# A change to a kernel

A Trainium2 kernel in Tile. Each change is traced through the code before it is run; then its result is given, and at the end why.

## The inputs

From the reference program:

~~~python
D_MODEL = 1024
BATCH = 1
SEQ = 1024
DEPTH = 1
CTX_LEN = 256
GRID_W = 64
N_HEADS = 8
QK_NOPE_DIM = 128
QK_ROPE_DIM = 64
V_HEAD_DIM = 128
Q_RANK = 384
KV_RANK = 256
ROPE_AXIS_DIM = QK_ROPE_DIM // 2
ROPE_BASE = 10000.0
Q_BLOCK = 128
S5_WIDTH = D_MODEL // 2
S5_GROUP = 16
S5_GROUPS = S5_WIDTH // S5_GROUP
S5_STATE = 64
S5_DT_MIN = 1e-3
S5_DT_MAX = 1e-1
PEER_HEADS = 8
PEER_N_KEYS = 128
PEER_EXPERTS = PEER_N_KEYS * PEER_N_KEYS
PEER_TOPK = 16
PEER_QUERY_DIM = 256
PEER_HALF = PEER_QUERY_DIM // 2
TOKEN_BLOCK = 128
IN_SPLIT_POINTS = (Q_RANK, Q_RANK + KV_RANK, Q_RANK + KV_RANK + QK_ROPE_DIM, Q_RANK + KV_RANK + QK_ROPE_DIM + S5_WIDTH, Q_RANK + KV_RANK + QK_ROPE_DIM + S5_WIDTH + D_MODEL)
IN_WIDTH = Q_RANK + KV_RANK + QK_ROPE_DIM + S5_WIDTH + 2 * D_MODEL
DEEPNORM_ALPHA = (2.0 * DEPTH) ** 0.25
DEEPNORM_BETA = (8.0 * DEPTH) ** -0.25
LN_EPS = 1e-6
N_MOD = 6
kernel_name = 'hybrid_mla_s5_peer_dit_block'
~~~

The reference program's inputs, by name, type and shape:

~~~text
x: float32 [1, 1024, 1024]
c: float32 [1, 1024]
ctx: float32 [1, 256, 1024]
c_ctx: float32 [1024]
w_mod: float32 [1, 1024, 6144]
b_mod: float32 [1, 6144]
w_in: float32 [1, 1024, 3264]
q_norm_g: float32 [1, 384]
kv_norm_g: float32 [1, 256]
w_uq: float32 [1, 384, 1536]
w_ukv: float32 [1, 256, 2048]
s5_a_re: float32 [1, 2, 32, 64]
s5_a_im: float32 [1, 2, 32, 64]
s5_log_dt: float32 [1, 2, 32]
s5_b_re: float32 [1, 2, 32, 64, 16]
s5_b_im: float32 [1, 2, 32, 64, 16]
s5_c_re: float32 [1, 2, 32, 16, 64]
s5_c_im: float32 [1, 2, 32, 16, 64]
s5_d: float32 [1, 512]
w_glu: float32 [1, 512, 2048]
w_out: float32 [1, 1024, 1024]
ln1_g: float32 [1, 1024]
ln1_b: float32 [1, 1024]
peer_wq: float32 [1, 1024, 2048]
peer_keys: float32 [1, 8, 2, 128, 128]
peer_u: float32 [1, 16384, 1024]
peer_v: float32 [1, 16384, 1024]
ln2_g: float32 [1, 1024]
ln2_b: float32 [1, 1024]
~~~

## The kernel

This version passes the check below. Parts that the changes do not touch are left out, as marked.

~~~python
import math
from contextlib import ExitStack
import concourse.bass as bass
import concourse.tile as tile
from concourse import mybir
from concourse._compat import with_exitstack
F32 = mybir.dt.float32
F32R = mybir.dt.float32r
I32 = mybir.dt.int32
U32 = mybir.dt.uint32
AF = mybir.ActivationFunctionType
ALU = mybir.AluOpType
AX = mybir.AxisListType
PSUM = bass.MemoryType.PSUM
MUL, ADD, SUB = ALU.mult, ALU.add, ALU.subtract
D = 1024
NL = 8
NT = 10
KEYS = 1280
EXPERTS = 16384
EPS = 1e-6
ALPHA = 2.0 ** 0.25
SCALE = 192.0 ** -0.5
GC1 = 0.044715
GC2 = math.sqrt(2.0 / math.pi)
# ... lines 26 to 42 stand in the diff
    nc = tc.nc
    V, S, PE, GP, SY = nc.vector, nc.scalar, nc.tensor, nc.gpsimd, nc.sync
    def dump(name, ap):
        if dbg and name in dbg:
            SY.dma_start(dbg[name], ap)
    def pool(name, bufs=1, side=None, space=None):
        kw = {"name": name, "bufs": bufs}
        if side:
            kw["side"] = side
# ... lines 52 to 57 stand in the diff
        if flip[0]:
            if scale is None:
                S.copy(o, i)
            else:
                S.activation(o, i, func=AF.Copy, scale=scale)
        elif scale is None:
            V.tensor_copy(o, i)
        else:
            V.tensor_scalar(o, i, scale, None, op0=MUL)
# ... lines 67 to 76 stand in the diff
    v_d = tc.dram_tile([8, 128, NT, 128], F32, name="v_d")
    sg_d = tc.dram_tile([NL, 128, 4, 128], F32, name="sg_d")
    mod_d = tc.dram_tile([4, D], F32, name="mod_d")
    us_d = tc.dram_tile([4, 128, 8, 192], F32, name="us_d")
    kd_d = [tc.dram_tile([240, 64], F32, name="kd_d%d" % q) for q in range(8)]
# ... lines 82 to 89 stand in the diff
        v = P.tile(n, F32, tag="rs_v" + u, name="rs_v")
        V.tensor_scalar(v, var, mul, eps, op0=MUL, op1=ADD)
        y = P.tile(n, F32, tag="rs_y" + u, name="rs_y")
        t = P.tile(n, F32, tag="rs_t" + u, name="rs_t")
        V.tensor_scalar(y.bitcast(I32), v.bitcast(I32), 1, None, op0=ALU.logical_shift_right)
        V.tensor_scalar(y.bitcast(I32), y.bitcast(I32), -1, 0x5F3759DF, op0=MUL, op1=ADD)
        for _ in range(3):
# ... lines 97 to 104 left out
    def normalize(xs, u="", P=None):
        n = len(xs)
        P = P or cols
        u += str(n) if n > 1 else ""
        mv = P.tile([128, n, 2], F32, tag="bn_a" + u, name="bn_a")
        for j, x in enumerate(xs):
            st = P.tile([128, 2, 6], F32, tag="bn_s" + u, name="bn_s")
            for i in range(2):
                V.bn_stats(st[:, i, :], x[:, i * 512:(i + 1) * 512])
            V.bn_aggr(mv[:, j, :], st)
# ... lines 115 to 119 left out
    def transpose8(x, put, tag="tp"):
        for h in range(2):
            pt = bank(tag, "tp", (128, 4, 128))
            for j in range(4):
                k = 4 * h + j
                PE.transpose(pt[:, j, :], x[:, k * 128:(k + 1) * 128], eye)
            put(h, pt)
    kpe_h = const.tile([128, KEYS], F32R, tag="kpe_h", name="kpe_h")
    kpe_l = const.tile([64, KEYS], F32R, tag="kpe_l", name="kpe_l")
    sil = const.tile([128, 8, 2], F32, tag="sil", name="sil")
    qng = const.tile([128, 3], F32, tag="qng", name="qng")
    W = pool("W")
    last = [None]
    def wload(src, shape):
# ... lines 134 to 139 left out
        flat = " ".join(names)
        v = t[:, 0:n] if len(shape) == 2 else t[:, 0:n].rearrange(f"p ({flat}) -> p {flat}", **dims)
        last[0] = SY.dma_start(v, src)
# ... lines 143 to 146 left out
    psum = pool("psum", space=PSUM)
    def bank(tag, name, shape=(128, 512)):
        return psum.tile(list(shape), F32, tag=tag, bufs={"tp": 1, "S": 3}.get(tag, 2), name=name)
    def split(hi, lo, x):
        S.copy(hi, x)
        V.tensor_tensor(lo, x, hi.bitcast(F32), op=SUB)
# ... lines 153 to 160 left out
    S.activation(sil, ccT, func=AF.Tanh, scale=0.5)
    V.scalar_tensor_tensor(sil, sil, 1.0, ccT, op0=ADD, op1=MUL)
    V.tensor_scalar(sil, sil, 0.5, None, op0=MUL)
    def c32(tag, p=None):
        return (p or s5).tile([128, 32], F32, tag=tag, name=tag)
    are, aim, ldt = c32("are"), c32("aim"), c32("ldt")
# ... lines 167 to 202 left out
    def project(n):
# ... lines 204 to 212 left out
        def put(h, pt, hm=hm, cond=cond):
# ... lines 214 to 240 left out
        V.tensor_scalar(kf, kr, 1.4426950408889634, MAGIC, op0=MUL, op1=ADD)
        V.tensor_scalar(kf, kf, MAGIC, None, op0=SUB)
        V.scalar_tensor_tensor(kr, kf, -0.693359375, kr, op0=MUL, op1=ADD)
        V.scalar_tensor_tensor(kr, kf, 2.12194440e-4, kr, op0=MUL, op1=ADD)
        V.tensor_scalar(kf, kf, 127.0, None, op0=ADD)
        V.tensor_copy(ki, kf)
        V.tensor_scalar(ki, ki, 23, None, op0=ALU.logical_shift_left)
# ... lines 248 to 251 left out
        V.tensor_tensor(o, pw2, ki.bitcast(F32), op=MUL)
    dtt, mag, ang = c32("dtt"), c32("mag"), c32("ang")
    exp_of(dtt, ldt)
    V.tensor_tensor(mag, are, dtt, op=MUL)
    exp_of(mag, mag)
    V.tensor_tensor(ang, aim, dtt, op=MUL)
    V.tensor_scalar(kf, ang, 1.0 / (2 * math.pi), MAGIC, op0=MUL, op1=ADD)
    V.tensor_scalar(kf, kf, MAGIC, None, op0=SUB)
# ... lines 260 to 263 left out
    S.activation(usn, ang, func=AF.Sin)
    S.activation(ucs, ang, func=AF.Sin, scale=0.5)
    V.tensor_tensor(ucs, ucs, ucs, op=MUL)
# ... lines 267 to 281 left out
        V.tensor_tensor(sq[0], r, r, op=MUL)
        V.tensor_tensor(sq[1], i, i, op=MUL)
        V.tensor_tensor(sq[2], r, i, op=MUL)
        V.tensor_tensor(r, sq[0], sq[1], op=SUB)
        V.tensor_tensor(i, sq[2], sq[2], op=ADD)
    for _ in range(3):
        csquare(u8r, u8i)
        V.tensor_tensor(r8, r8, r8, op=MUL)
# ... lines 290 to 318 left out
    V.tensor_tensor(den, are, are, op=MUL)
    V.tensor_tensor(t1, aim, aim, op=MUL)
    V.tensor_tensor(den, den, t1, op=ADD)
    V.reciprocal(den, den)
    V.tensor_scalar(am1, pwr[:, 1, :], -1.0, None, op0=ADD)
    V.tensor_tensor(fr, am1, are, op=MUL)
    V.tensor_tensor(t1, pwi[:, 1, :], aim, op=MUL)
    V.tensor_tensor(fr, fr, t1, op=ADD)
    V.tensor_tensor(fr, fr, den, op=MUL)
    V.tensor_tensor(fi, pwi[:, 1, :], are, op=MUL)
    V.tensor_tensor(t1, am1, aim, op=MUL)
    V.tensor_tensor(fi, fi, t1, op=SUB)
    V.tensor_tensor(fi, fi, den, op=MUL)
# ... lines 332 to 349 left out
    def s5_build(q):
# ... lines 351 to 358 left out
        V.tensor_tensor(Er, pr4, br4, op=MUL)
        V.tensor_tensor(Et, pi4, bi4, op=MUL)
        V.tensor_tensor(Er, Er, Et, op=SUB)
        V.tensor_tensor(Ei, pr4, bi4, op=MUL)
        V.tensor_tensor(Et, pi4, br4, op=MUL)
        V.tensor_tensor(Ei, Ei, Et, op=ADD)
        ks = s5.tile([128, 3, 64], F32, tag="ks", name="ks")
        for d, cols_ in ((0, ((0, 0), (64, 7))), (64, ((0, 0),))):
            rows = slice(d, d + 64)
            ps = bank("tp", "pk")
# ... lines 369 to 388 left out
        for i, E in ((0, Er), (1, Ei)):
            pp = bank("tp", "pp", (128, 4, 128))
# ... lines 391 to 400 left out
        GP.tensor_tensor(Rr, pr4, cr4, op=MUL)
        GP.tensor_tensor(Et8, pi4, cn4, op=MUL)
        GP.tensor_tensor(Rr, Rr, Et8, op=ADD)
        GP.tensor_tensor(Ri, pr4, cn4, op=MUL)
        GP.tensor_tensor(Et8, pi4, cr4, op=MUL)
        GP.tensor_tensor(Ri, Ri, Et8, op=SUB)
# ... lines 407 to 423 left out
    def s5_states(q, t):
        t["st"] = []
        for i in range(2):
            Pm = t["P"][i]
            st = s5.tile([128, 4, 160], F32, tag="st%d" % i, bufs=2, name="st")
# ... lines 429 to 436 left out
    def s5_out(q, t):
        g0 = 4 * q
        phr, phi = t["ph"]
        sr, si = t["st"]
        T, Rm = t["T"], t["R"]
# ... lines 442 to 445 left out
        gi = s5.tile([128, 4, 160], F32, tag="gi", bufs=2, name="gi")
        S.copy(dec, r8[:, g0:g0 + 4].unsqueeze(2).to_broadcast([128, 4, 160]))
        S.copy(dec[:, :, 0:1], zero4)
        V.tensor_tensor(w1t, sr, phr, op=MUL)
        V.tensor_tensor(w2t, si, phi, op=MUL)
        V.tensor_tensor(gr, w1t, w2t, op=ADD)
        V.tensor_tensor(w1t, si, phr, op=MUL)
        V.tensor_tensor(w2t, sr, phi, op=MUL)
        V.tensor_tensor(gi, w1t, w2t, op=SUB)
        f2 = "p g j -> p (g j)"
        for o, g in ((sr, gr), (si, gi)):
            V.tensor_tensor_scan(out=o.rearrange(f2), data0=dec.rearrange(f2), data1=g.rearrange(f2), initial=0.0,
                                 op0=MUL, op1=ADD)
        Hr, Hi = gr[:, :, 0:128], gi[:, :, 0:128]
        e = slice(31, 159)
# ... lines 461 to 466 left out
        pY = bank("acc", "pY", (128, 4, 8, 16))
# ... lines 468 to 471 left out
        S.copy(yv, pY.rearrange("p g l c -> p l g c"))
# ... lines 473 to 476 left out
        S.activation(z, yf, func=AF.Square)
        V.tensor_scalar(z, z, GC1, 1.0, op0=MUL, op1=ADD)
        V.tensor_tensor(z, z, yf, op=MUL)
        S.activation(z, z, func=AF.Tanh, scale=GC2)
        V.scalar_tensor_tensor(z, z, 1.0, yf, op0=ADD, op1=MUL)
        lo = 64 * (q % 2)
        for h in range(2):
            pt = bank("acc", "ptg", (128, 4, 128))
            zt = s5.tile([64, 4, 128], F32, tag="zt", bufs=1, name="zt")
            for j in range(4):
# ... lines 487 to 501 stand in the diff
    w1b = [wload(a["w_in1"][:, k:k + 4, 0:384], [128, 4, 384]) for k in (0, 4)]
    wk = [wload(a["w_ukv"][:, k, :], [128, 2048]) for k in range(2)]
    U = s5.tile([128, 32, 192], F32, tag="U", name="U")
    ul = us_d.rearrange("b (g c) l j -> l c (b g) j", c=16)
    for l in range(8):
        SY.dma_start(U[16 * l:16 * l + 16], ul[l])
    SY.dma_start(qng, a["q_norm_g"])
    kng = pre.tile([128, 2], F32, tag="kng", name="kng")
    SY.dma_start(kng, a["kv_norm_g"])
    ropt = pre.tile([128, 8, 128], F32, tag="ropt", name="ropt")
    SY.dma_start(ropt, a["rope_tok"])
    def compress(n):
# ... lines 514 to 516 left out
        SY.dma_start(hm.rearrange("p a b -> p (a b)"), hm_d[n])
        pb = bank("mm", "pb")
# ... lines 519 to 521 left out
        junk = pre.tile([128, 256], F32, tag="junk", name="junk")
        ss = cols.tile([128, 1], F32, tag="ss", name="ss")
        S.activation(junk, pb[:, 0:256], func=AF.Square, accum_out=ss)
# ... lines 525 to 527 left out
        if ctxt:
            S.copy(nrm[:, 256:320], pb[:, 256:320])
            S.copy(nrm[:, 320:384], pb[:, 256:320])
        else:
# ... lines 532 to 534 left out
            S.copy(nrm[:, 320:384], nrm[:, 256:320])
        pt = bank("S", "pt2", (128, 4, 128))
        for j in range(3):
            PE.transpose(pt[:, j, :], nrm[:, j * 128:(j + 1) * 128], eye)
        ko = n * 128
        for j in range(2):
            S.activation(ckvT[:, j, ko:ko + 128], pt[:, j, :], func=AF.Copy, scale=kng[:, j:j + 1])
        S.copy(kpe_h[:, ko:ko + 128], pt[:, 2, :])
        V.tensor_tensor(kpe_l[:, ko:ko + 128], pt[0:64, 2, :], kpe_h[0:64, ko:ko + 128].bitcast(F32), op=SUB)
    def values(n):
        for h in range(2):
            ps = bank("mm", "pv")
            for k in range(2):
                PE.matmul(ps, ckvT[:, k, n * 128:(n + 1) * 128], wk[k][:, 1024 + h * 512:1536 + h * 512],
                          start=(k == 0), stop=(k == 1))
            vt = pre.tile([128, 512], F32, tag="kv", bufs=3, name="vt")
            S.copy(vt, ps)
            S.dma_start(v_d[4 * h:4 * h + 4, :, n, :].rearrange("h p d -> p h d"), vt.rearrange("p (h d) -> p h d", h=4))
    def keys(h, c0, c1):
        ps = bank("mm", "pk")
        for k in range(2):
            PE.matmul(ps[:, 0:c1 - c0], wk[k][:, h * 128:(h + 1) * 128], ckvT[:, k, c0:c1],
                      start=(k == 0), stop=(k == 1))
        kt = pre.tile([128, 512], F32, tag="kv", bufs=3, name="kt")
        S.copy(kt[:, 0:c1 - c0], ps[:, 0:c1 - c0])
        S.dma_start(k_d[h, :, c0:c1], kt[:, 0:c1 - c0])
    for n in range(NT):
        if n < 8:
            s5_states(n, parts[n])
        if n < 7:
# ... lines 565 to 572 stand in the diff
        for c, n0, n1 in ((0, 4, 8), (1, 8, 10)):
            if n0 <= n < n1:
                for h in range(8 * (n - n0) // (n1 - n0), 8 * (n - n0 + 1) // (n1 - n0)):
                    keys(h, 512 * c, 512 * c + 512)
    values(NT - 1)
# ... lines 578 to 583 left out
    dump("sg", sg_d)
    s5.release()
    pre.release()
    def modulation_rows(M):
        rows = M.tile([128, 512], F32, tag="rows", name="rows")
        brow = M.tile([128, 512], F32, tag="brow", name="brow")
        for r in range(2):
            ps = bank("acc", "pr")
            for j in range(4):
                SY.dma_start(brow[32 * j:32 * j + 1, :], a["b_row"][r, j:j + 1, :])
            for k in range(8):
                wt = wload(a["w_mod_b"][r, k], [128, 4, 512])
                for j in range(4):
                    PE.matmul(ps[32 * j:32 * j + 1, :], sil[:, k, 0:1], wt[:, j, :],
                              start=(k == 0), stop=(k == 7), tile_position=(0, 32 * j))
                yield
            for j in range(4):
                row = 2 * r + j // 2
                sl = slice(32 * j, 32 * j + 1)
                V.scalar_tensor_tensor(rows[sl, :], ps[sl, :], 1.0 if row == 2 else 0.0, brow[sl, :],
                                       op0=ADD, op1=ADD)
                SY.dma_start(mod_d[row:row + 1, (j % 2) * 512:(j % 2) * 512 + 512], rows[sl, :])
    if stop == "pre":
        psum.release()
        W.release()
        cols.release()
        const.release()
        return
    R = {}
    def open_retrieval():
        R["pp"] = pp = pool("pp", side="right")
        R["rows"] = pool("rows", bufs=RB, side="right")
        R["diag"] = [pp.tile([128, 4, 4, 32], F32, tag="diag%d" % i, name="diag") for i in range(2)]
        for d in R["diag"]:
            V.memset(d, 0.0)
    def fin(i, P):
        t = P.tile([128, D], F32, tag="fin", name="fin")
        SY.dma_start(t, (mod_d[3], a["ln2_g"], a["ln2_b"])[i].partition_broadcast(128))
        return t
    def attention(A, grp, att):
        nt = len(grp)
        ntok = 128 * nt
# ... lines 626 to 631 left out
        for i, l in enumerate(grp):
# ... lines 633 to 643 left out
            pt = bank("tp", "ptc", (128, 4, 128))
# ... lines 645 to 649 left out
        A = pool("A")
        late = []
        def finish(P, sm3, vt, i, h):
# ... lines 653 to 656 left out
            for b0, b1 in ((0, 4), (4, 8), (8, 10)):
                pt = bank("tp", "pt", (128, 4, 128))
# ... lines 659 to 665 left out
        for pr in range(4):
# ... lines 667 to 671 left out
            for j in (2, 3, 0, 1):
                ps = bank("mm", "pq")
                for k in range(3):
                    PE.matmul(ps[:, 0:ntok], wq[:, k, j * 128:(j + 1) * 128], cqT[:, k, :], start=(k == 0), stop=(k == 2))
                if j < 2:
                    qh = A.tile([128, ntok], F32R, tag="qnh", bufs=2, name="qnh")
# ... lines 678 to 685 left out
            for hh in range(2):
                h = 2 * pr + hh
                lo = 64 * hh
                st = A.tile([128, ntok], F32R, tag="qst", bufs=2, name="qst")
# ... lines 690 to 699 left out
                vt = A.tile([128, NT, 128], F32, tag="vt", bufs=2, name="vh")
                SY.dma_start(vt, v_d[h])
                qh, ql = qn[hh]
                for i in range(nt):
# ... lines 704 to 706 left out
                    for c in range(3):
                        c0, w = 512 * c, (512 if c < 2 else 256)
                        cs = slice(c0, c0 + w)
                        ps = bank("S", "pS")[:, 0:w]
# ... lines 711 to 721 left out
                    P = A.tile([128, KEYS], F32, tag="P", bufs=2, name="P")
                    sm3 = cols.tile([128, 3], F32, tag="sm3", name="sm3")
                    for c in range(3):
                        c0, w = 512 * c, (512 if c < 2 else 256)
                        S.activation(P[:, c0:c0 + w], pS[c], func=AF.Exp, scale=SCALE, bias=mb,
                                     accum_out=sm3[:, c:c + 1])
# ... lines 728 to 736 left out
    def gates(A, grp, att):
        nt = len(grp)
        hmT, sgT = [], []
        for i, l in enumerate(grp):
            hmT.append(A.tile([128, 8, 128], F32, tag="hmT%d" % i, name="hmT"))
            SY.dma_start(hmT[i].rearrange("p a b -> p (a b)"), hm_d[l + 2])
            sgT.append(A.tile([128, 4, 128], F32, tag="sgT%d" % i, name="sgT"))
            SY.dma_start(sgT[i].rearrange("p a b -> p (a b)"), sg_d[l].rearrange("p a b -> p (a b)"))
        for j in range(4):
            cs = slice(j * 256, (j + 1) * 256)
# ... lines 747 to 765 left out
    def close(B, H, grp, mT):
        nt = len(grp)
        def table(src):
# ... lines 769 to 772 left out
        for i, l in enumerate(grp):
            xs.append(B.tile([128, D], F32, tag="x%d" % i, name="xr"))
            SY.dma_start(xs[i], a["x"][l])
        ga = table(mod_d[0])
        ws = [wload(a["w_out"][j], [128, 8, 256]) for j in range(4)]
        tabs = [ga] + [table(t) for t in (a["ln1_g"], a["ln1_b"], mod_d[2], mod_d[1])]
        h2T = []
        C = pool("C", bufs=3)
        for i, l in enumerate(grp):
            x = xs[i]
            for j in range(4):
                cs = slice(j * 256, (j + 1) * 256)
                ps = bank("mm", "po")
                for k in range(8):
                    PE.matmul(ps[:, 0:256], mT[i][:, k, :], ws[j][:, k, :], start=(k == 0), stop=(k == 7))
                t = B.tile([128, 256], F32, tag="ot", bufs=2, name="ot")
                V.tensor_tensor(t, ps[:, 0:256], tabs[0][:, cs], op=MUL)
                V.scalar_tensor_tensor(x[:, cs], x[:, cs], ALPHA, t, op0=MUL, op1=ADD)
# ... lines 791 to 794 left out
            h2T.append(H.tile([128, 8, 128], F32, tag="h2T%d" % i, name="h2T"))
# ... lines 796 to 798 left out
            if l not in DENSE:
                S.dma_start(h2_d[l], x)
            def put(h, pt, i=i):
                evac(h2T[i][:, 4 * h:4 * h + 4, :], pt)
            transpose8(x, put)
            if l in DENSE:
                S.dma_start(h2T_d[l], h2T[i].rearrange("p k t -> p (k t)"))
        C.release()
        return h2T
    def route(gi, grp, H, h2T):
        B = pool("T%d" % gi, side="right")
        nt = len(grp)
        ntok = 128 * nt
        V16 = [B.tile([128, 16, 16], F32, tag="V16_%d" % i, name="V16") for i in range(nt)]
        I16 = [B.tile([128, 16, 16], U32, tag="I16_%d" % i, name="I16") for i in range(nt)]
# ... lines 814 to 817 left out
            V.max(out=vals[:, 8:16], in_=alt)
            V.max_index(out=idx[:, 8:16], in_max=vals[:, 8:16], in_values=alt)
        TS = [B.tile([128, 8, 16], F32, tag="TS%d" % i, name="TS") for i in range(nt)]
        TP = [B.tile([128, 8, 16], U32, tag="TP%d" % i, name="TP") for i in range(nt)]
        ef = [B.tile([128, 128], F32, tag="ef%d" % i, name="ef") for i in range(nt)]
# ... lines 823 to 830 stand in the diff
            cs = slice(64 * half, 64 * half + 64)
            sif = B.tile([128, 4, 2, 16], F32, tag="sif", name="sif")
            V.tensor_copy(sif.rearrange("p h z k -> p (h z) k"), I16[i][:, 8 * half:8 * half + 8])
            pi = B.tile([128, 2, 4, 16], U32, tag="pi", name="pi")
            pf = pi.bitcast(F32)
            V.tensor_scalar(pi[:, 0], TP[i][:, hs], 4, None, op0=ALU.logical_shift_right)
# ... lines 837 to 843 stand in the diff
                    V.tensor_tensor(oh, io, pf[:, z, p].unsqueeze(3).to_broadcast(sh4), op=ALU.is_equal)
                    V.tensor_tensor(oh, oh, sif[:, p, z, :].unsqueeze(2).to_broadcast(sh4), op=MUL)
                    V.tensor_reduce(ev[:, z, p], oh, axis=AX.X, op=ADD)
            V.scalar_tensor_tensor(ef[i][:, cs], ev[:, 0].rearrange("p h k -> p (h k)"), 128.0,
                                   ev[:, 1].rearrange("p h k -> p (h k)"), op0=MUL, op1=ADD)
            g = res[grp[i]][3][:, cs]
            gv = g.rearrange("p (h k) -> p h k", k=16)
            V.tensor_tensor(gv, TS[i][:, hs], TS[i][:, hs, 0:1].to_broadcast([128, 4, 16]), op=SUB)
            S.activation(g, g, func=AF.Exp)
            gs = cols.tile([128, 4], F32, tag="gs", name="gs")
            V.tensor_reduce(gs, gv, axis=AX.X, op=ADD)
# ... lines 855 to 861 stand in the diff
            res[grp[i]][1].append(ei)
        for h in range(8):
            wq2 = wload(a["peer_wq"][h], [128, 2, 8, 128])
            kt2 = B.tile([128, 2, 128], F32, tag="keysT", bufs=2, name="keysT")
            SY.dma_start(kt2, a["keysT"][:, 2 * h:2 * h + 2, :])
            for z in range(2):
                hz = 2 * h + z
                ps = bank("mm", "pqr")
                for i in range(nt):
                    for k in range(8):
                        PE.matmul(ps[:, i * 128:(i + 1) * 128], wq2[:, z, k, :], h2T[i][:, k, :],
                                  start=(k == 0), stop=(k == 7))
                qh = B.tile([128, ntok], F32, tag="qh", bufs=1 if gi == 1 else 2, name="qh")
                S.copy(qh, ps[:, 0:ntok])
                for i in range(nt):
                    pz = bank("mm", "pz")
                    PE.matmul(pz[:, 0:128], qh[:, i * 128:(i + 1) * 128], kt2[:, z, :], start=True, stop=True)
                    sc_ = B.tile([128, 128], F32, tag="sc", bufs=SCB, name="sc")
                    S.copy(sc_, pz[:, 0:128])
                    sc2 = B.tile([128, 128], F32, tag="sc2", bufs=SC2, name="sc2")
                    top16(V16[i][:, hz, :], I16[i][:, hz, :], sc_, sc2)
            for i in range(nt):
                cand = B.tile([128, 16, 16], F32, tag="cand", name="cand")
                cand2 = B.tile(sh4, F32, tag="oh", name="cand2").rearrange("p a b c -> p (a b c)")[:, 0:256]
                V.tensor_tensor(cand, V16[i][:, 2 * h, :].unsqueeze(2).to_broadcast([128, 16, 16]),
                                V16[i][:, 2 * h + 1, :].unsqueeze(1).to_broadcast([128, 16, 16]), op=ADD)
                top16(TS[i][:, h, :], TP[i][:, h, :], cand.rearrange("p a b -> p (a b)"), cand2)
# ... lines 889 to 946 stand in the diff
        hh = N.tile([128, 8, ntok], F32R, tag="hh", name="hh")
        hl = N.tile([128, 8, ntok], F32R, tag="hl", name="hl")
        for i, l in enumerate(grp):
            t = wload(h2T_d[l].rearrange("p (k t) -> p k t", k=8), [128, 8, 128])
            ts = slice(128 * i, 128 * i + 128)
            split(hh[:, :, ts], hl[:, :, ts], t)
        tags = ("acc", "acc", "S", "S", "S", "tp")
        acc = [[bank(tags[2 * i + hf], "fd") for hf in range(2)] for i in range(nt)]
        def halves(x, tag):
            hi, lo = (N.tile(list(x.shape), F32R, tag=tag + n, bufs=2, name=tag) for n in "hl")
            split(hi, lo, x)
            return hi, lo
        def values_of(b, ah, al, vh, vl):
            for i in range(nt):
                ts = slice(128 * i, 128 * i + 128)
                for hf in range(2):
                    cs = slice(512 * hf, 512 * hf + 512)
                    o = acc[i][hf]
                    PE.matmul(o, ah[:, ts], vh[:, cs], start=(b == 0), stop=False)
                    PE.matmul(o, al[:, ts], vh[:, cs], start=False, stop=False)
                    PE.matmul(o, ah[:, ts], vl[:, cs], start=False, stop=(b == EXPERTS // 128 - 1))
        late = None
# ... lines 969 to 976 stand in the diff
                ps = bank("mm", "pd")[:, 0:ntok]
                for k in range(8):
                    PE.matmul(ps, uh[:, k, :], hh[:, k, :], start=(k == 0), stop=False)
                    PE.matmul(ps, ul[:, k, :], hh[:, k, :], start=False, stop=False)
                    PE.matmul(ps, uh[:, k, :], hl[:, k, :], start=False, stop=(k == 7))
                w = N.tile([128, ntok], F32, tag="act", bufs=2, name="act")
# ... lines 983 to 989 stand in the diff
                al = N.tile([128, ntok], F32R, tag="al", bufs=2, name="al")
                split(ah, al, w)
                if late:
                    values_of(*late)
                late = 2 * p + c, ah, al, vh, vl
            yield
        values_of(*late)
        for i, l in enumerate(grp):
            settle(l, acc[i], N, "d")
    def score(l, ei):
        pp, rows = R["pp"], R["rows"]
        h2 = pp.tile([128, D], F32, tag="h2", bufs=H2B, name="h2")
        SY.dma_start(h2, h2_d[l])
        dots = pp.tile([128, 128], F32, tag="dots", bufs=2, name="dots")
        for s in range(128):
            ub = rows.tile([128, D], F32, tag="row", name="ub")
# ... lines 1006 to 1013 stand in the diff
        pp, rows, diag = R["pp"], R["rows"], R["diag"]
        z = pp.tile([128, 128], F32, tag="zz", name="zz")
        V.tensor_tensor(z, dots, dots, op=MUL)
        V.tensor_scalar(z, z, GC1, 1.0, op0=MUL, op1=ADD)
        V.tensor_tensor(z, z, dots, op=MUL)
        S.activation(z, z, func=AF.Tanh, scale=GC2)
        V.scalar_tensor_tensor(z, z, 1.0, dots, op0=ADD, op1=MUL)
        V.scalar_tensor_tensor(z, z, 0.5, g, op0=MUL, op1=MUL)
        if l in VEC:
            f = pp.tile([128, D], F32, tag="f", name="f")
            for s in range(128):
# ... lines 1025 to 1032 stand in the diff
                    V.tensor_scalar(f, vb, z[:, 0:1], None, op0=MUL)
            settle(l, f, pp)
        else:
            pt = bank("acc", "ptW")
            PE.transpose(pt[:, 0:128], z, eye)
            wT = pp.tile([128, 128], F32, tag="wT", bufs=2, name="wT")
            S.copy(wT, pt[:, 0:128])
            wq = wT.rearrange("p (q j) -> p q j", q=4)
            acc = [bank("acc", "acc") for _ in range(2)]
            for b in range(8):
# ... lines 1043 to 1045 left out
                V.memset(df[:, :, old:old + 33 * 3 + 1:33], 0.0)
                V.tensor_copy(df[:, :, new:new + 33 * 3 + 1:33], wq[:, :, new:new + 4])
                for jj in range(4):
                    for q in range(4):
                        t = 32 * q + 4 * b + jj
# ... lines 1051 to 1058 stand in the diff
            settle(l, acc, pp)
    def settle(l, acc, pp, u="f"):
        f = pp.tile([128, D], F32, tag="f", name="f") if isinstance(acc, list) else acc
        gt = fin(0, pp)
        if isinstance(acc, list):
            for hf in range(2):
                V.tensor_tensor(f[:, hf * 512:(hf + 1) * 512], acc[hf], gt[:, hf * 512:(hf + 1) * 512], op=MUL)
        else:
            V.tensor_tensor(f, f, gt, op=MUL)
        h1 = pp.tile([128, D], F32, tag="h1", name="h1")
        SY.dma_start(h1, h1_d[l])
        V.scalar_tensor_tensor(f, h1, ALPHA, f, op0=MUL, op1=ADD)
        normalize([f], u)
        V.tensor_tensor(f, f, fin(1, pp), op=MUL)
        V.tensor_tensor(f, f, fin(2, pp), op=ADD)
        SY.dma_start(out[l], f)
    def front(gi, grp, before):
        AM = pool("AM%d" % gi)
        att = [AM.tile([128, D], F32, tag="att%d" % i, name="att") for i in range(len(grp))]
        A = pool("Q")
        if gi == 0:
            M = pool("M", side="right")
        side = modulation_rows(M) if gi == 0 else iter(())
        for _ in range(TPRE[gi - 1]):
            next(before, None)
        for _ in attention(A, grp, att):
            for _ in range(2):
                next(side, None)
            for _ in range(TSTEP[gi - 1]):
                next(before, None)
        for _ in side:
            pass
        for _ in before:
            pass
        A.release()
        A = pool("G%d" % gi)
        gates(A, grp, att)
        A.release()
        if gi == 0:
            M.release()
            open_retrieval()
        H = pool("H%d" % gi, side="right")
        A = pool("MT%d" % gi)
        mT = []
        for i in range(len(grp)):
            mT.append(A.tile([128, 8, 128], F32, tag="mT%d" % i, name="mT"))
            def put(h, pt, i=i):
                evac(mT[i][:, 4 * h:4 * h + 4, :], pt, scale=0.5)
            transpose8(att[i], put)
        B = pool("B%d" % gi)
        h2T = close(B, H, grp, mT)
        B.release()
        A.release()
        AM.release()
        return route(gi, grp, H, h2T)
    res = {}
    steps = front(0, GROUPS[0], iter(()))
    with tc.high_priority(offset=PRIO[0]):
        steps = front(1, GROUPS[1], steps)
    for l in GROUPS[0]:
        retrieve(*res[l])
    with tc.high_priority(offset=PRIO[1]):
        steps = front(2, GROUPS[2], steps)
        for _ in steps:
            pass
# ... lines 1124 to 1130 stand in the diff
            pass
    N.release()
    psum.release()
    for n in ("rows", "pp"):
        R[n].release()
    W.release()
    cols.release()
    const.release()
def _rope_tables():
    import numpy as np
    t = np.arange(1024)
    inv = np.power(np.float32(10000.0), -np.arange(0, 32, 2, dtype=np.float32) / np.float32(32))
    ar = (t // 64).astype(np.float32)[:, None] * inv
    ac = (t % 64).astype(np.float32)[:, None] * inv
    cos = np.concatenate([np.cos(ar), np.cos(ar), np.cos(ac), np.cos(ac)], 1).astype(np.float32)
    sin = np.concatenate([-np.sin(ar), np.sin(ar), -np.sin(ac), np.sin(ac)], 1).astype(np.float32)
    return cos, sin
def _layout(inputs):
    import numpy as np
    g = {k: np.asarray(v) for k, v in inputs.items()}
    o = {}
    swap = np.concatenate([np.arange(16, 32), np.arange(0, 16), np.arange(48, 64), np.arange(32, 48)])
    def kblk(w, n):
        k = w.shape[0] // 128
        return w.reshape(k, 128, w.shape[1] // n, n).transpose(2, 1, 0, 3)
    o["x"] = g["x"].reshape(128, 8, 1024).transpose(1, 0, 2)
    o["ctx"] = g["ctx"].reshape(32, 8, 1024).transpose(1, 0, 2).reshape(2, 128, 1024)
    o["ccT"] = np.stack([g["c"][0], g["c_ctx"]]).reshape(2, 8, 128).transpose(2, 1, 0)
    wm = g["w_mod"][0]
    o["w_mod_a"] = wm[:, :2048].reshape(8, 128, 2048)
    o["w_mod_b"] = wm[:, 2048:].reshape(8, 128, 2, 2048).transpose(2, 0, 1, 3).reshape(2, 8, 128, 4, 512)
    o["b_col"] = g["b_mod"][0, :2048].reshape(16, 128).T
    o["b_row"] = g["b_mod"][0, 2048:].reshape(2, 4, 512)
    wi = g["w_in"][0]
    w1 = np.concatenate([wi[:, 384:640], wi[:, 640:704], wi[:, 640:704][:, swap], wi[:, 704:1216]], 1)
    o["w_in1"] = w1.reshape(8, 128, 896).transpose(1, 0, 2)
# ... lines 1167 to 1169 left out
    o["w_glu"] = kblk(g["w_glu"][0], 256).reshape(2, 4, 128, 4, 256).transpose(1, 2, 0, 3, 4)
    o["w_out"] = kblk(g["w_out"][0], 256)
    o["peer_wq"] = kblk(g["peer_wq"][0], 128).reshape(8, 2, 128, 8, 128).transpose(0, 2, 1, 3, 4)
    o["keysT"] = g["peer_keys"][0].reshape(16, 128, 128).transpose(2, 0, 1)
    o["q_norm_g"] = g["q_norm_g"][0].reshape(3, 128).T
    o["kv_norm_g"] = g["kv_norm_g"][0].reshape(2, 128).T
    uq = g["w_uq"][0].reshape(384, 4, 2, 192)
    pe = uq[:, :, :, 128:]
    uq = np.concatenate([uq[:, :, :, :128].reshape(384, 4, 256), pe.reshape(384, 4, 128),
                         pe[:, :, :, swap].reshape(384, 4, 128)], 2)
    o["w_uq"] = uq.reshape(3, 128, 4, 512).transpose(2, 1, 0, 3)
    ukv = g["w_ukv"][0].reshape(256, 8, 2, 128).transpose(0, 2, 1, 3).reshape(2, 128, 2048)
    o["w_ukv"] = ukv.transpose(1, 0, 2)
    cos, sin = _rope_tables()
    rt = np.concatenate([cos, sin], 1).reshape(128, 8, 128)
    o["rope_tok"] = rt
    rf = np.stack([cos, sin]).reshape(2, 128, 8, 64).transpose(3, 0, 2, 1).reshape(64, 2, 1024)
    o["rope_feat"] = np.concatenate([rf, rf], 0)
    for n in ("s5_a_re", "s5_a_im"):
        o[n] = g[n][0].transpose(0, 2, 1).reshape(128, 32)
    o["s5_log_dt"] = g["s5_log_dt"][0]
    for n in ("s5_b_re", "s5_b_im"):
        o[n] = g[n][0].transpose(0, 2, 1, 3).reshape(128, 32, 16)
    for n in ("s5_c_re", "s5_c_im"):
        o[n] = g[n][0].transpose(0, 3, 1, 2).reshape(128, 32, 16)
    o["s5_d"] = g["s5_d"][0].reshape(32, 16)
    for n in ("ln1_g", "ln1_b", "ln2_g", "ln2_b"):
        o[n] = g[n][0]
    o["peer_u"] = g["peer_u"][0]
# ... lines 1199 to 1207 stand in the diff
    import concourse.bacc as _bacc
    import concourse.tile as _tile
    from concourse import mybir as _mybir
    from concourse.bass_utils import run_bass_kernel_spmd as _run
    arrays = {f"in_{k}": v for k, v in _layout(inputs).items()}
    nc = _bacc.Bacc("TRN2", target_bir_lowering=False, num_devices=1)
    aps = {}
    for name, v in arrays.items():
        aps[name[3:]] = nc.dram_tensor(name, v.shape, _mybir.dt.from_np(v.dtype), kind="ExternalInput").ap()
# ... lines 1217 to 1221 left out
    return _np.ascontiguousarray(got.transpose(1, 0, 2)).reshape(1, 1024, 1024)
~~~

## The check

Each version is built for the chip and then run in the instruction-level simulator with its race detector on. The run must end, and the outputs must be finite and agree with the reference within bounds. A version can fail by a data race, a semaphore race, a deadlock, NaN or inf, wrong values, a read of memory that it has not written, or a refusal by the build. The simulator fills memory that was never written with NaN and refuses most reads of bytes that still belong to an earlier tile. Tile gives a tile its slot at its first write; tiles of one tag take their slots in the order in which the code first writes them, while other ready work may be reordered; a deadlock over slots is found when the kernel is built. The race detector takes semaphore waits and drains, with what follows from them, as order. Queue order serves between TensorE's matmuls and transposes, except in the row-tile case below; on another engine it does not order a compute instruction's write after an earlier compute instruction's read, whatever the distance. It also counts as data races, when nothing orders them, two engines on one PSUM bank and 32-partition quadrant, reads included; two matmuls from different row tiles of one tiling mode into one bank and quadrant; and two Pool instructions in which different Q7 cores both read or both write the same 16 partitions, the cores being counted from each operand's start partition. A wait on an engine's compute instruction covers its earlier compute instructions. Most reads of SBUF or PSUM bytes last written under another tensor's name are refused, padding included.

## Change 1, to the kernel above

~~~diff
--- before.py
+++ after.py
@@ -26,17 +26,23 @@
 MAGIC = 12582912.0
 WBUFS = 4
 NRES = 4
+NEI = 3
 RB = 7
 SCB = 2
 SC2 = 1
 H2B = 1
 HMB = 3
-GROUPS = ((0, 1), (2, 3, 4), (5, 6, 7))
+GROUPS = ((0, 1, 2), (3, 4, 5), (6, 7))
 DENSE = (3, 4, 5)
 VEC = (6, 7)
 TSTEP = (4, 2)
 TPRE = (0, 0)
-RATIO = (1, 1)
+CHUNK = 32
+GTP = 2
+STB = 1
+FIRST = 0
+EB = 3
+EBANK = "S"
 PRIO = (0, 1500, 0)
 @with_exitstack
 def block_kernel(ctx: ExitStack, tc: tile.TileContext, a: dict, out: bass.AP, dbg=None, stop=None):
@@ -52,6 +58,7 @@
         if space is not None:
             kw["space"] = space
         return tc.alloc_tile_pool(**kw)
+    FI = (GP if FIRST else V).tensor_scalar
     flip = [0]
     def evac(o, i, scale=None):
         flip[0] ^= 1
@@ -67,10 +74,8 @@
     const = pool("const")
     eye = const.tile([128, 128], F32, tag="eye", name="eye")
     SY.dma_start(eye, a["eye"])
-    iota16 = const.tile([128, 16], F32, tag="iota16", name="iota16")
-    SY.dma_start(iota16, a["iota16"])
-    tok = const.tile([128, 1], F32, tag="tok", name="tok")
-    SY.dma_start(tok, a["tok"])
+    iota = const.tile([128, 128], F32, tag="iota", name="iota")
+    SY.dma_start(iota, a["iota"])
     cols = pool("cols", bufs=4)
     hm_d = tc.dram_tile([NT, 128, 8 * 128], F32, name="hm_d")
     k_d = tc.dram_tile([8, 128, KEYS], F32, name="k_d")
@@ -82,8 +87,7 @@
     h1_d = tc.dram_tile([NL, 128, D], F32, name="h1_d")
     h2_d = tc.dram_tile([NL, 128, D], F32, name="h2_d")
     h2T_d = tc.dram_tile([NL, 128, D], F32, name="h2T_d")
-    DTOK = 128 * len(DENSE)
-    gT_d = tc.dram_tile([EXPERTS + 128, DTOK], F32, name="gT_d")
+    gT_d = tc.dram_tile([128 * len(DENSE) // CHUNK, 128, 128, CHUNK], F32, name="gT_d")
     def rstd_of(var, eps, mul=1.0, u="", P=None):
         n = list(var.shape)
         P = P or cols
@@ -487,15 +491,7 @@
                 l = 4 * h + j
                 PE.transpose(pt[0:64, j, :], z[:, l * 64:(l + 1) * 64], eye)
             S.activation(zt, pt[0:64], func=AF.Copy, scale=0.5)
-            last[0] = S.dma_start(sg_d[4 * h:4 * h + 4, lo:lo + 64, q // 2, :].rearrange("l p c -> p l c"), zt)
-    zeros = const.tile([128, 128], F32, tag="zeros", name="zeros")
-    V.memset(zeros, 0.0)
-    blank = gT_d[0:EXPERTS].rearrange("e t -> (e t)").rearrange("(c p r) -> c p r", p=128, r=D).rearrange(
-        "c p (a b) -> c p a b", b=128)
-    def clear(n):
-        m = EXPERTS * DTOK // (128 * D)
-        for c in range(n * m // 8, (n + 1) * m // 8):
-            S.dma_start(blank[c], zeros.unsqueeze(1).to_broadcast([128, D // 128, 128]))
+            S.dma_start(sg_d[4 * h:4 * h + 4, lo:lo + 64, q // 2, :].rearrange("l p c -> p l c"), zt)
     zero4 = s5.tile([128, 4, 1], F32, tag="zero4", name="zero4")
     GP.memset(zero4, 0.0)
     parts = [s5_build(0)]
@@ -565,8 +561,6 @@
             parts.append(s5_build(n + 1))
         if 0 < n < 9:
             s5_out(n - 1, parts[n - 1])
-            with tc.issue_after(last[0].ins):
-                clear(n - 1)
         compress(n)
         if n:
             values(n - 1)
@@ -823,8 +817,6 @@
         for l in grp:
             res[l] = [l, [], None, (B.tile([128, 128], F32, tag="g%d" % l, name="g") if l in DENSE else
                                R["pp"].tile([128, 128], F32, tag="g", bufs=NRES, name="g"))]
-        put = [[R["pp"].tile([128, 128], dt, tag=n, bufs=len(DENSE), name=n) for dt, n in ((F32, "ad"), (I32, "ix"))]
-               if l in DENSE else None for l in grp]
         sh4 = [128, 2, 16, 16]
         def choose(i, half):
             hs = slice(4 * half, 4 * half + 4)
@@ -837,7 +829,7 @@
             V.tensor_scalar(pi[:, 1], TP[i][:, hs], 15, None, op0=ALU.bitwise_and)
             V.tensor_copy(pf, pi)
             ev = pf
-            io = iota16.unsqueeze(1).unsqueeze(1).to_broadcast(sh4)
+            io = iota[:, 0:16].unsqueeze(1).unsqueeze(1).to_broadcast(sh4)
             for z in range(2):
                 for p in (slice(0, 2), slice(2, 4)):
                     oh = B.tile(sh4, F32, tag="oh", name="oh")
@@ -855,7 +847,6 @@
             V.reciprocal(gs, gs)
             V.tensor_tensor(gv, gv, gs.unsqueeze(2).to_broadcast([128, 4, 16]), op=MUL)
             if grp[i] in DENSE:
-                spread(B, DENSE.index(grp[i]), half, ef[i], res[grp[i]][3], *put[i])
                 return
             ei = R["pp"].tile([128, 64], I32, tag="ei%d" % half, bufs=NRES, name="ei")
             V.tensor_copy(ei, ef[i][:, cs])
@@ -889,58 +880,48 @@
             if h % 4 == 3:
                 for i in range(nt):
                     choose(i, h // 4)
-                if h == 3 and any(put):
-                    waiting.append(parting)
             yield
+        places = []
         for i, l in enumerate(grp):
-            if l not in VEC + DENSE:
-                pt = bank("tp", "ptE", (128, 4, 128))
-                PE.transpose(pt[:, 0, :], ef[i], eye)
-                eiT = R["pp"].tile([128, 128], I32, tag="eiT", bufs=2, name="eiT")
-                V.tensor_copy(eiT, pt[:, 0, :])
+            if l in VEC:
+                continue
+            pt = bank("tp", "ptE", (128, 4, 128))
+            PE.transpose(pt[:, 0, :], ef[i], eye)
+            eiT = R["pp"].tile([128, 128], I32, tag="pli" if l in DENSE else "eiT", bufs=1 if l in DENSE else NEI, name="eiT")
+            V.tensor_copy(eiT, pt[:, 0, :])
+            if l in DENSE:
+                PE.transpose(pt[:, 1, :], res[l][3], eye)
+                pl = R["pp"].tile([128, 3, 128], F32, tag="pl", bufs=2, name="pl")
+                S.mul(pl[:, 2], pt[:, 1, :], 0.5)
+                V.tensor_scalar(pl[:, 1].bitcast(I32), eiT, 7, None, op0=ALU.logical_shift_right)
+                V.tensor_copy(pl[:, 0], pl[:, 1].bitcast(I32))
+                V.tensor_scalar(eiT, eiT, 127, None, op0=ALU.bitwise_and)
+                V.tensor_copy(pl[:, 1], eiT)
+                places.append((DENSE.index(l), pl))
+            else:
                 res[l][2] = eiT
         B.release()
         H.release()
-    puts = []
-    def parting():
-        part = cols.tile([1, 1], F32, tag="part", name="part")
-        SY.dma_start(part, gT_d[0:1, 0:1])
-    def spread(B, i, half, ef, g, ad, ix):
-        two = B.tile([128, 2, 16, 16], F32, tag="oh", name="two").rearrange("p a b c -> p (a b c)")
-        wr, junk = two[:, 0:128], two[:, 128:256]
-        n = 64 * half + 64
-        cs = slice(n - 64, n)
-        V.tensor_copy(wr[:, 0:n], g[:, 0:n])
-        for h in range(4 * half, 4 * half + 4):
-            own = slice(16 * h, 16 * h + 16)
-            V.memset(wr[:, own], 0.0)
-            for s in range(16 * h, 16 * h + 16):
-                V.scalar_tensor_tensor(junk[:, 0:n], ef[:, 0:n], ef[:, s:s + 1], wr[:, 0:n], op0=ALU.is_equal, op1=MUL,
-                                       accum_out=ad[:, s:s + 1])
-            V.memset(wr[:, own], 1024.0)
-        place, spare, av = wr[:, cs], junk[:, cs], ad[:, cs]
-        V.tensor_scalar(place, av, 512.0, None, op0=ALU.is_gt)
-        V.tensor_tensor(av, av, g[:, cs], op=ADD)
-        V.tensor_scalar(av, av, 0.5, None, op0=MUL)
-        SY.dma_start(spare, a["spare"][:, cs])
-        V.tensor_scalar(spare, spare, float(EXPERTS * DTOK + (16384 - 128) * i), None, op0=ADD)
-        V.scalar_tensor_tensor(spare, ef[:, cs], float(-DTOK), spare, op0=MUL, op1=ADD)
-        V.tensor_tensor(spare, spare, place, op=MUL)
-        V.scalar_tensor_tensor(place, ef[:, cs], float(DTOK), spare, op0=MUL, op1=ADD)
-        V.tensor_scalar(ix[:, cs], place, tok, float(128 * i), op0=ADD, op1=ADD)
-        flat = gT_d.rearrange("e (t o) -> (e t) o", o=1)
-        def one(s):
-            st = GP.indirect_dma_start(out=flat, out_offset=bass.IndirectOffsetOnAxis(ap=ix[:, s:s + 1], axis=0),
-                                       in_=ad[:, s:s + 1], in_offset=None)
-            for x in puts:
-                tc.declare_no_dep(st.ins, x.ins, reason="other places, or the other half, which a read of the table parts")
-            puts.append(st)
-        for s in range(n - 64, n):
-            waiting.append(lambda s=s: one(s))
-    waiting = []
-    def proceed(n):
-        for _ in range(min(n, len(waiting))):
-            waiting.pop(0)()
+        if places:
+            E = pool("E%d" % gi, side="right")
+            for i, pl in places:
+                for c in range(128 // CHUNK):
+                    spread(E, i, c, pl)
+                    yield
+            E.release()
+    def spread(E, i, c, pl):
+        stage = E.tile([128, 128, CHUNK], F32, tag="stage", bufs=STB, name="stage")
+        for q in range(0, CHUNK, 4):
+            ps = bank(EBANK, "pe", (128, 4, 128))
+            for k in range(4):
+                t = c * CHUNK + q + k
+                first = E.tile([128, 128], F32, tag="first", bufs=EB, name="first")
+                second = E.tile([128, 128], F32, tag="second", bufs=EB, name="second")
+                FI(first, iota, pl[:, 0, t:t + 1], None, op0=ALU.is_equal)
+                V.tensor_scalar(second, iota, pl[:, 1, t:t + 1], pl[:, 2, t:t + 1], op0=ALU.is_equal, op1=MUL)
+                PE.matmul(ps[:, k, :], second, first, start=True, stop=True)
+            S.copy(stage[:, :, q:q + 4].rearrange("p i t -> p t i"), ps)
+        SY.dma_start(gT_d[i * (128 // CHUNK) + c], stage)
     def dense(N, grp):
         nt = len(grp)
         ntok = 128 * nt
@@ -969,8 +950,9 @@
         for p in range(EXPERTS // 256):
             ut = wload(a["peer_uT"][p], [128, 2, 8, 128])
             vt = wload(a["peer_v"][256 * p:256 * p + 256].rearrange("(c p) d -> p c d", c=2), [128, 2, D])
-            gt = N.tile([128, 2, ntok], F32, tag="gt", bufs=2, name="gt")
-            SY.dma_start(gt, gT_d[256 * p:256 * p + 256].rearrange("(c p) t -> p c t", c=2))
+            if p % GTP == 0:
+                gt = N.tile([128, ntok // CHUNK, 2 * GTP, CHUNK], F32, tag="gt", bufs=2, name="gt")
+                SY.dma_start(gt, gT_d[:, :, 2 * p:2 * p + 2 * GTP, :].rearrange("c j i t -> j c i t"))
             for c in range(2):
                 uh, ul = halves(ut[:, c], "u")
                 vh, vl = halves(vt[:, c], "v")
@@ -983,7 +965,8 @@
                 xg = N.tile([128, ntok], F32, tag="xg", bufs=2, name="xg")
                 S.activation(w, ps, func=AF.Square, scale=math.sqrt(GC1))
                 V.scalar_tensor_tensor(w, w, 1.0, ps, op0=ADD, op1=MUL)
-                V.tensor_tensor(xg, ps, gt[:, c, :], op=MUL)
+                V.tensor_tensor(xg.rearrange("p (c t) -> p c t", t=CHUNK), ps.rearrange("p (c t) -> p c t", t=CHUNK),
+                                gt[:, :, 2 * (p % GTP) + c, :], op=MUL)
                 S.activation(w, w, func=AF.Tanh, scale=GC2)
                 V.scalar_tensor_tensor(w, w, 1.0, xg, op0=ADD, op1=MUL)
                 ah = N.tile([128, ntok], F32R, tag="ah", bufs=2, name="ah")
@@ -1006,8 +989,6 @@
             GP.indirect_dma_start(out=ub, out_offset=None, in_=a["peer_u"],
                                   in_offset=bass.IndirectOffsetOnAxis(ap=ei[s // 64][:, s % 64:s % 64 + 1], axis=0))
             V.scalar_tensor_tensor(ub, ub, 1.0, h2, op0=MUL, op1=MUL, accum_out=dots[:, s:s + 1])
-            if s % RATIO[0] == 0:
-                proceed(RATIO[1])
         return dots
     def retrieve(l, ei, eiT, g):
         dots = score(l, ei)
@@ -1025,8 +1006,6 @@
                 vb = rows.tile([128, D], F32, tag="row", name="vb")
                 GP.indirect_dma_start(out=vb, out_offset=None, in_=a["peer_v"],
                                       in_offset=bass.IndirectOffsetOnAxis(ap=ei[s // 64][:, s % 64:s % 64 + 1], axis=0))
-                if s % RATIO[0] == 0:
-                    proceed(RATIO[1])
                 if s:
                     V.scalar_tensor_tensor(f, vb, z[:, s:s + 1], f, op0=MUL, op1=ADD)
                 else:
@@ -1051,8 +1030,6 @@
                         vb = rows.tile([128, D], F32, tag="row", name="vb")
                         GP.indirect_dma_start(out=vb, out_offset=None, in_=a["peer_v"],
                                               in_offset=bass.IndirectOffsetOnAxis(ap=eiT[:, t:t + 1], axis=0))
-                        if (t + b) % RATIO[0] == 0:
-                            proceed(RATIO[1])
                         for hf in range(2):
                             PE.matmul(acc[hf][32 * q:32 * q + 32, :], dg[:, q, jj, :], vb[:, hf * 512:(hf + 1) * 512],
                                       start=(b == 0 and jj == 0), stop=(b == 7 and jj == 3), tile_position=(0, 32 * q))
@@ -1124,7 +1101,6 @@
     for l in range(2, NL):
         if l not in DENSE:
             retrieve(*res[l])
-    proceed(len(waiting))
     N = pool("N")
     with tc.high_priority(offset=PRIO[2]):
         for _ in dense(N, DENSE):
@@ -1199,9 +1175,7 @@
     o["peer_v"] = g["peer_v"][0]
     o["peer_uT"] = g["peer_u"][0].reshape(64, 2, 128, 8, 128).transpose(0, 4, 1, 3, 2)
     o["eye"] = np.eye(128, dtype=np.float32)
-    o["tok"] = np.arange(128, dtype=np.float32).reshape(128, 1)
-    o["spare"] = 128 * np.tile(np.arange(128, dtype=np.float32), (128, 1))
-    o["iota16"] = np.tile(np.arange(16, dtype=np.float32), (128, 1))
+    o["iota"] = np.tile(np.arange(128, dtype=np.float32), (128, 1))
     return {k: np.ascontiguousarray(v) for k, v in o.items()}
 def kernel(**inputs):
     import numpy as _np
~~~

### Trace

1. Hunks in order.
- Constants: `NEI = 3`, `GROUPS = ((0, 1, 2), (3, 4, 5), (6, 7))`, `CHUNK = 32`, `GTP = 2`, `STB = 1`, `FIRST = 0`, `EB = 3`, `EBANK = "S"`; `RATIO` goes.
- `FI` is bound to `V.tensor_scalar`, since `FIRST = 0`.
- `iota16` and `tok` give way to `iota` [128, 128].
- `gT_d` becomes [12, 128, 128, 32].
- `zeros`, `blank`, `clear` and the `issue_after` call go.
- The `put` tiles and the old `spread` call go; `io` reads `iota[:, 0:16]`.
- The tail of `route` gains `pli`, `pl`, pool `E` and the new `spread` (tags `stage`, `first`, `second`, PSUM tag "S").
- `dense` loads `gt` every second `p` and indexes it anew.
- The `proceed` calls go; the layout supplies `iota`.

2. Is the dense index right? `peer_uT` is `reshape(64, 2, 128, 8, 128)`, so partition j of `ps` holds expert 256p + 128c + j, which is block 2p+c.
`pl[:, 0]` = e >> 7, `pl[:, 1]` = e & 127 and `pl[:, 2]` = 0.5 g, each laid out [slot, token].
`matmul(ps[:, k, :], second, first)` gives out[j, i] = sum over slots of [lo == j] g/2 [hi == i]. Repeated experts add up in that sum.
`stage[j, i, t]` goes to `gT_d[4i + c]`, and `DENSE.index(l)` matches the token offset `128 * i` of `hh`.
The load `gT_d[:, :, 2p:2p+4, :]` as "j c i t" gives [128, 12, 4, 32]. At p=0 the index is 0, 1; at p=1 it is 2, 3 (blocks 2, 3); at p=62 blocks 124..127 are loaded; at p=63 index 2, 3 gives 126, 127. The indices agree.

3. Who writes `gT_d` before it is read? Three tiles × four chunks cover indices 0..11, and q = 0..28 fills all 32 columns of `stage`. The removed zero fill is therefore not needed. `for _ in before: pass` in `front(2)` exhausts route 1 before `dense` is traced.

4. Operands of the tail. `pl[:, 1].bitcast(I32)` is written by the shift, read into `pl[:, 0]`, then overwritten from `eiT`, all on VectorE under Tile's dependencies. Both pointer scalars of `second` are fp32, so they share a dtype. `S.mul` reads `pt[:, 1, :]` and VectorE reads `pt[:, 0, :]` of one tile, which Tile serializes per bank. Each matmul in `spread` writes 128 columns with start and stop, so no group accumulates and clearing the written-bits loses nothing.

5. Can `bufs=2` on `pl` hold three tiles? `GROUPS[1]` is (3, 4, 5), all in DENSE, so the tail loop makes three tiles from `R["pp"].tile([128, 3, 128], F32, tag="pl", bufs=2, name="pl")`.
- Tile 3 takes slot 0 and tile 4 takes slot 1.
- Tile 5 is first written by `S.mul(pl[:, 2], pt[:, 1, :], 0.5)` and needs slot 0.
- Slot 0 is freed after its last reader, the `first`/`second` ops of `spread(E, 0, 3, pl)`.
The spread of tile 3 is traced later in the code, so the question is whether it can run before the write of tile 5.

6. What does `spread` need first? It writes tiles of `E = pool("E%d" % gi, side="right")`, opened directly after `B.release()` and `H.release()`.
The right side holds pp, rows, H1 and T1 (route's `B`) in that order. After both releases, E1 starts where H1 started. The body of `alloc_tile_pool` is not printed; this placement is read from the release order.
- E holds `stage` (128·32·4 = 16384 B), then `first` and `second` (3 × 512 B each), 19456 B in all.
- H1 holds three `h2T` tiles of 4096 B, 12288 B.
So the last 7168 B of E lie on the start of T1. `stage` alone reaches 4096 B into T1. Tiles in E that overlap T1 can be written only once those bytes are released.

7. When is T1 released? Its tiles read in the tail are `ef[i]` and `g%d`.
- For tile 5, `PE.transpose(pt[:, 0, :], ef[2], eye)` needs the single "tp" slot, freed when tile 4's `V.tensor_copy(eiT, ...)` and `S.mul` finish. Tile 4 has slot 1 of `pl`, so both finish.
- `eiT` under tag "pli" has `bufs=1`. Tile 4's last read, `V.tensor_copy(pl[:, 1], eiT)`, finishes without touching tile 5.
- `PE.transpose(pt[:, 1, :], res[5][3], eye)` needs only `pt`.
Both transposes of tile 5 complete without a `pl` slot, and they are the last readers of T1 tiles. T1 and H1 are released, so E opens. No cycle runs through SBUF pools.

8. Does a cycle run through PSUM? While tile 5 waits, its `pt` holds the only "tp" slot until `S.mul` runs. The spread of tile 3 uses "S" banks.
With `TSTEP[1] = 2`, route 1 is traced inside `attention` of group 2: eight yields for h, then twelve for spread. The tail is traced at the ninth `next`, together with the first spread chunk.
- Attention takes three "S" tiles `pS[0..2]` per (h, i), which are freed by the three Exp activations writing `P` (`bufs=2`).
- `P` is freed by `finish`, whose transposes need `bank("tp", "pt", ...)`.
- "tp" tiles are first written in code order, so every `finish` traced after the tail waits for tile 5's `pt`, which waits for all four chunks of tile 3.

9. Run the interleave. The yield of `attention` lies in left-out lines, so its frequency cannot be confirmed. The calls come two at a time.
- Yield 5 makes calls 9 and 10: the tail with chunk 0, then chunk 1.
- Attention code follows.
- Yield 6 makes chunks 2 and 3.
The "S" tiles of chunks 2 and 3 come after the `pS` tiles traced between yields 5 and 6, and those are freed by Exp, which needs a `P` slot.
With `late` deferring `finish` by one step, the `P` written just before yield 5 still awaits a `finish` traced after the tail, so it holds one slot.
- The first (h, i) after yield 5 takes the other slot, provided the earlier `finish` was traced before the tail.
- A second (h, i) before yield 6 finds both `P` slots waiting on "tp". Its three `pS` tiles are never freed, and chunk 2 gets no "S" bank.
- The cycle is then `pl` slot → chunk 2 → "S" → `P` → "tp" → `S.mul` → `pl` slot.

10. How many (h, i) lie between yields? Route 1 has 20 yields and route 0 has 8 with `TSTEP[0] = 4`. `modulation_rows` has 16 yields at two per attention yield, which fits 8 attention yields, one per head. One yield per head means nt = 2 pairs between yields for group (6, 7), which is the failing case. A yield per (h, i) would leave one pair between yields, and the cycle might not close. A `finish` placed between the score matmuls and the Exp does not help, since the second pair still needs a `P` slot freed through "tp".

11. Remaining places. `NEI = 3` covers `eiT` of tiles 0, 1, 2. The tag "g" and each `ei` tag have five users on `NRES = 4`; tile 7 waits for tile 0, whose `retrieve` is traced before `front(2)`. The range loop from 2 lies partly in unprinted context: if `for l in GROUPS[0]` now retrieves tile 2, `for l in range(2, NL)` retrieves it a second time. That keeps its slots longer but writes the same output. SBUF totals cannot be formed.

12. Weighing. The values and indices are consistent. The fault met first is the third `pl` tile on two slots: it holds the only "tp" bank while the spread that would free it queues on "S" behind attention work that needs "tp". The count of 16 modulation yields points to one yield per head, which closes the cycle. The forecast is a deadlock over slots, found at build.

Verdict before the run: it deadlocks (chance of passing: 22 in 100).

### Result

The version deadlocked.

~~~text
DeadlockException: Deadlock detected!
Tile vh_18090 (needed by I-18091, InstDMACopy from kernel.py::695) is waiting for a slot of tag 'vt' of pool 'A' (bufs=2); all of that tag's slots are held by vh_17020, vh_17557.
Tile pt_17593 (needed by I-17594, InstMatmult from kernel.py::654) is waiting for a slot of tag 'tp' of pool 'psum' (bufs=1); all of that tag's slots are held by ptE_17168.
Tile pl_17173 (needed by I-17174, InstActivation from kernel.py::895) is waiting for a slot of tag 'pl' (without tag= or offset=, a tile's tag is its name) of pool 'pp' (bufs=2); all of that tag's slots are held by pl_17151, pl_17162.
Tile first_17700 (needed by I-17702, InstTensorScalarPtr from kernel.py::920) is waiting for a slot of tag 'first' (without tag= or offset=, a tile's tag is its name) of pool 'E1' (bufs=3); all of that tag's slots are held by first_17685, first_17690, first_17695.
Tile second_17701 (needed by I-17703, InstTensorScalarPtr from kernel.py::921) is waiting for a slot of tag 'second' (without tag= or offset=, a tile's tag is its name) of pool 'E1' (bufs=3); all of that tag's slots are held by second_17686, second_17691, second_17696.
Tile kh_18577 (needed by I-18579, InstTensorCopy from kernel.py::155) is waiting for a slot of tag 'kh0' of pool 'A' (bufs=1); all of that tag's slots are held by kh_18078.
Tile kh_18581 (needed by I-18583, InstTensorCopy from kernel.py::155) is waiting for a slot of tag 'kh1' of pool 'A' (bufs=1); all of that tag's slots are held by kh_18082.
Tile kh_18585 (needed by I-18587, InstTensorCopy from kernel.py::155) is waiting for a slot of tag 'kh2' of pool 'A' (bufs=1); all of that tag's slots are held by kh_18086.
Tile w_19833 (needed by I-19834, InstDMACopy from kernel.py::146) is waiting for a slot of tag 'w' (without tag= or offset=, a tile's tag is its name) of pool 'W' (bufs=4); all of that tag's slots are held by w_18041, w_18575, w_19829, w_19831.
[cut]
~~~

## Trying a fix

Steps 5, 8 and 9 found it: `pl_17173` of tile 5 waits on `pl_17151` and `pl_17162`, so `ptE_17168` keeps "tp" from `pt_17593`. Three places must survive until `spread`; packing index and gate gives three slots without enlarging `pp`.

~~~diff
--- before.py
+++ after.py
@@ -888,16 +888,13 @@
             pt = bank("tp", "ptE", (128, 4, 128))
             PE.transpose(pt[:, 0, :], ef[i], eye)
-            eiT = R["pp"].tile([128, 128], I32, tag="pli" if l in DENSE else "eiT", bufs=1 if l in DENSE else NEI, name="eiT")
-            V.tensor_copy(eiT, pt[:, 0, :])
             if l in DENSE:
                 PE.transpose(pt[:, 1, :], res[l][3], eye)
-                pl = R["pp"].tile([128, 3, 128], F32, tag="pl", bufs=2, name="pl")
-                S.mul(pl[:, 2], pt[:, 1, :], 0.5)
-                V.tensor_scalar(pl[:, 1].bitcast(I32), eiT, 7, None, op0=ALU.logical_shift_right)
-                V.tensor_copy(pl[:, 0], pl[:, 1].bitcast(I32))
-                V.tensor_scalar(eiT, eiT, 127, None, op0=ALU.bitwise_and)
-                V.tensor_copy(pl[:, 1], eiT)
+                pl = R["pp"].tile([128, 2, 128], F32, tag="pl", bufs=len(DENSE), name="pl")
+                V.tensor_copy(pl[:, 0].bitcast(I32), pt[:, 0, :])
+                S.mul(pl[:, 1], pt[:, 1, :], 0.5)
                 places.append((DENSE.index(l), pl))
             else:
+                eiT = R["pp"].tile([128, 128], I32, tag="eiT", bufs=NEI, name="eiT")
+                V.tensor_copy(eiT, pt[:, 0, :])
                 res[l][2] = eiT
         B.release()
@@ -906,9 +903,14 @@
             E = pool("E%d" % gi, side="right")
             for i, pl in places:
+                at = E.tile([128, 2, 128], F32, tag="at", bufs=1, name="at")
+                ids = pl[:, 0].bitcast(I32)
+                V.tensor_scalar(at[:, 0].bitcast(I32), ids, 7, None, op0=ALU.logical_shift_right)
+                V.tensor_scalar(at[:, 1].bitcast(I32), ids, 127, None, op0=ALU.bitwise_and)
+                V.tensor_copy(at, at.bitcast(I32))
                 for c in range(128 // CHUNK):
-                    spread(E, i, c, pl)
+                    spread(E, i, c, at, pl)
                     yield
             E.release()
-    def spread(E, i, c, pl):
+    def spread(E, i, c, at, pl):
         stage = E.tile([128, 128, CHUNK], F32, tag="stage", bufs=STB, name="stage")
         for q in range(0, CHUNK, 4):
@@ -918,6 +920,6 @@
                 first = E.tile([128, 128], F32, tag="first", bufs=EB, name="first")
                 second = E.tile([128, 128], F32, tag="second", bufs=EB, name="second")
-                FI(first, iota, pl[:, 0, t:t + 1], None, op0=ALU.is_equal)
-                V.tensor_scalar(second, iota, pl[:, 1, t:t + 1], pl[:, 2, t:t + 1], op0=ALU.is_equal, op1=MUL)
+                FI(first, iota, at[:, 0, t:t + 1], None, op0=ALU.is_equal)
+                V.tensor_scalar(second, iota, at[:, 1, t:t + 1], pl[:, 1, t:t + 1], op0=ALU.is_equal, op1=MUL)
                 PE.matmul(ps[:, k, :], second, first, start=True, stop=True)
             S.copy(stage[:, :, q:q + 4].rearrange("p i t -> p t i"), ps)
~~~

Tile 5 gets its own `pl` slot, so its `ptE` frees "tp" without any spread. In `pp`, three 1024-byte slots replace 3584 bytes of `pl` and `pli`. Pool `E` grows to 20480 bytes, within the space of H1 and T1, and its single `at` slot is freed in trace order. The main remaining risk is the larger `gt` in `N` and unprinted space; a second cycle that the first one hid is also possible. Chance of passing: 74 in 100.

The patched version passed the check.

The run confirms that `pl` with `bufs=len(DENSE)` ends the deadlock, that the packed index and gate give right values, and that `at` and `gt` fit; it was not run on a chip. The patch cures the fault for the check and keeps the change whole. It gives up one overlap: with one `at` slot, the next tile's split waits for the previous tile's last chunk. The packing was not tested apart from the third slot. `range(2, NL)` still retrieves tile 2 a second time.

## Why change 1 failed

The rule comes from the message: once all slots of a tag are held, a further tile of that tag waits until an earlier one is released. When the readers are traced only after the loop that makes the tiles, fewer slots than members leave a later tile's first write waiting for those readers. This deadlocks when the readers in turn wait, directly or through other work, for something that the blocked write holds up.

The single "tp" slot also stands in the kernel before the change. There dense tiles took no `pt` in the tail, and the `put` tiles had `bufs=len(DENSE)`.

On a chip. The build stops while the instructions are being ordered, so no program exists and nothing reaches a chip.

The trace in hindsight. Steps 5, 8 and 9 decided it and hold.

Step 11 is false in "lies partly in unprinted context": `for l in GROUPS[0]` and `for l in range(2, NL)` with `if l not in DENSE: retrieve(*res[l])` are both printed. Tile 2 is retrieved twice, and the patched version keeps this.

Step 6 inferred the placement of E1 from the release order; the `first` tiles holding slots show that E1 opened. Steps 9 and 10 rested on the left-out yield and `late` lines. The deadlock settles that the cycle closes, and it fits one yield per head. The waits on `P` and "S" remain unprinted.

To carry over. When a loop makes one tile per group member and the readers are traced only after the loop, interleaved with other work, compare `bufs` with the group size. If it is smaller, list what the blocked first write still holds, such as a one-slot PSUM tag, and test whether the path to those readers needs it.
